# A change to a kernel

A Trainium2 kernel in raw Bass for eight cores. Each change is traced through the code before it is run; then its result is given, and at the end why.

## The inputs

From the reference program:

~~~python
D_MODEL = 1024
BATCH = 1
SEQ = 1024
DEPTH = 2
N_MIXERS = 3
ROPE_THETA = 500000.0
EPS = 1e-6
BLOCK = 128
A_HEADS = 16
A_KV_HEADS = 4
A_HEAD_DIM = D_MODEL // A_HEADS
A_ROT_DIM = A_HEAD_DIM // 4
A_WINDOW = 128
B_CONV_WIDTH = 3
C_HEADS = 16
C_NOPE_DIM = 64
C_ROPE_DIM = 32
C_V_DIM = 64
C_Q_RANK = 384
C_KV_RANK = 256
D_FF = ((8 * D_MODEL + 767) // 768) * 256
N_LAYERS_A = (DEPTH + N_MIXERS - 1) // N_MIXERS
N_LAYERS_B = (DEPTH + N_MIXERS - 2) // N_MIXERS
N_LAYERS_C = DEPTH // N_MIXERS
kernel_name = 'hybrid_swa_sink_shortconv_mla_swiglu'
_drawn_inputs = setup_inputs
def setup_inputs(seed: int = 0) -> dict:
    key = jax.random.key(seed)
    ks = jax.random.split(key, 24)
    d = D_MODEL
    out_scale = (2 * DEPTH) ** -0.5
    qkv_width = (A_HEADS + 2 * A_KV_HEADS) * A_HEAD_DIM
    dqk = C_NOPE_DIM + C_ROPE_DIM
    return {
        'x': _normal(ks[0], (BATCH, SEQ, d), 1.0),
        'positions': jax.random.randint(ks[1], (BATCH, 1), 0, 4096, dtype=jnp.int32) + jnp.arange(SEQ, dtype=jnp.int32)[None, :],
        'mix_norm': 1.0 + _normal(ks[2], (DEPTH, d), 0.02),
        'ffn_norm': 1.0 + _normal(ks[3], (DEPTH, d), 0.02),
        'a_w_qkv': _normal(ks[4], (N_LAYERS_A, d, qkv_width), d ** -0.5),
        'a_q_norm': 1.0 + _normal(ks[5], (N_LAYERS_A, A_HEAD_DIM), 0.02),
        'a_k_norm': 1.0 + _normal(ks[6], (N_LAYERS_A, A_HEAD_DIM), 0.02),
        'a_sinks': _normal(ks[7], (N_LAYERS_A, A_HEADS), 0.5),
        'a_w_o': _normal(ks[8], (N_LAYERS_A, A_HEADS * A_HEAD_DIM, d), (A_HEADS * A_HEAD_DIM) ** -0.5 * out_scale),
        'b_w_in': _normal(ks[9], (N_LAYERS_B, d, 3 * d), d ** -0.5),
        'b_conv_w': _normal(ks[10], (N_LAYERS_B, B_CONV_WIDTH, d), B_CONV_WIDTH ** -0.5),
        'b_w_out': _normal(ks[11], (N_LAYERS_B, d, d), d ** -0.5 * out_scale),
        'c_w_down': _normal(ks[12], (N_LAYERS_C, d, C_Q_RANK + C_KV_RANK + C_ROPE_DIM), d ** -0.5),
        'c_q_a_norm': 1.0 + _normal(ks[13], (N_LAYERS_C, C_Q_RANK), 0.02),
        'c_kv_a_norm': 1.0 + _normal(ks[14], (N_LAYERS_C, C_KV_RANK), 0.02),
        'c_w_q_up': _normal(ks[15], (N_LAYERS_C, C_Q_RANK, C_HEADS * dqk), C_Q_RANK ** -0.5),
        'c_w_kv_up': _normal(ks[16], (N_LAYERS_C, C_KV_RANK, C_HEADS * (C_NOPE_DIM + C_V_DIM)), C_KV_RANK ** -0.5),
        'c_q_norm': 1.0 + _normal(ks[17], (N_LAYERS_C, dqk), 0.02),
        'c_k_norm': 1.0 + _normal(ks[18], (N_LAYERS_C, dqk), 0.02),
        'c_w_o': _normal(ks[19], (N_LAYERS_C, C_HEADS * C_V_DIM, d), (C_HEADS * C_V_DIM) ** -0.5 * out_scale),
        'f_w_gate_up': _normal(ks[20], (DEPTH, d, 2 * D_FF), d ** -0.5),
        'f_w_down': _normal(ks[21], (DEPTH, D_FF, d), D_FF ** -0.5 * out_scale),
    }
def setup_inputs(seed=0):
    import zlib
    import numpy as np
    out = dict(_drawn_inputs(seed))
    spreads = {}
    factors = {'mix_norm': 3.528, 'ffn_norm': 4.784, 'a_q_norm': 8.0, 'a_k_norm': 8.0, 'a_sinks': 29.915}
    for name, (base, spread) in spreads.items():
        noise = np.random.default_rng([zlib.crc32(name.encode()), seed]).standard_normal(out[name].shape)
        drawn = base * np.exp(spread * noise) if base else spread * noise
        out[name] = jnp.asarray(drawn.astype(out[name].dtype))
    for name, factor in factors.items():
        out[name] = (out[name] * factor).astype(out[name].dtype)
    return out
~~~

## The kernel

This version passes the check below. Parts that the changes do not touch are left out, as marked.

~~~python
import concourse.bass as bass
import numpy as np
from concourse import mybir
F32 = mybir.dt.float32
F32R = mybir.dt.float32r
I32 = mybir.dt.int32
ALU = mybir.AluOpType
ACT = mybir.ActivationFunctionType
N_CORES = 8
P = 128
D = 1024
S = 1024
KT = D // P
OWN = S // N_CORES
CW = 3
HALO = CW - 1
EPS = 1e-6
FF = ((8 * D + 767) // 768) * 256
FF_TILES = FF // P
HQ, HKV, HD = 16, 4, 64
GRP = HQ // HKV
WINDOW = 128
ROT = HD // 4
THETA = 500000.0
NEG = -1e30
FULL = OWN + HALO
CTX = FULL + WINDOW
T_CTX, T_FULL, T_OWN = slice(0, CTX), slice(CTX - FULL, CTX), slice(CTX - OWN, CTX)
QB = FULL // 2
KB = QB + WINDOW - 1
KH = KB // 2
KEY0 = CTX - FULL - WINDOW + 1
KEY_TILES = [KEY0 + QB * qt + KH * kt for qt in range(2) for kt in range(2)]
PIECE = 2048
TV, TO = 2, 5
TQ = (0, 1, 3, 4)
PER_HALF = KT // 2
WARM = 4
N_UNITS = 8
GU0 = TO + 4
DN0 = GU0 + FF_TILES
CU = DN0 + FF_TILES // 2
BB = CU + KT
OUT = BB + KT // 2
GU1 = OUT + KT // 2
DN1 = GU1 + FF_TILES
N_PIECES = DN1 + FF_TILES // 2
PER_PIECE = PIECE // P
SLOTS = 13
RING = 4
AHEAD = RING
E_CU, E_BB = FF_TILES, FF_TILES + KT
MUL_FFN1, MUL_CONV = FF_TILES + KT // 2, FF_TILES
FF_PAIRS = FF_TILES // 2
G_MIX, G_FFN, G_CONV = 0, 2 * KT, 4 * KT
G_Q = G_CONV + CW * KT
G_K = G_Q + 1
G_SINK = G_K + 1
G_INV = G_SINK + 4 * N_UNITS
G_COLS = G_INV + 1
C_ID, C_PERM, C_ONE, C_HALF, C_MASK = 0, P, 2 * P, 2 * P + 1, 2 * P + 4
C_COLS = C_MASK + 2 * KB
HALF_X, HALF_W = PER_HALF * CTX, PER_HALF * 2 * P
FIRST_COLS = (HALF_W + HALF_X + G_COLS, HALF_W + HALF_X)
C_AT = (CTX + 7) // 8 * 8
SQ_STEPS = int(np.log2(KT))
ANGLE_STEPS = 12
ROUND = 1.5 * 2.0 ** 23
PI_IN = 3.1415925
PASSES = ((0, 0), (0, 1), (1, 0))
class Sums:
    def __init__(self, first, kt, stage, before, banks):
        self.first, self.kt, self.stage, self.before, self.banks = first, kt, stage, before, banks
        self.pieces = KT * kt // PER_PIECE
    def at_piece_end(self, m):
        return self.kt * (m + 1) % PER_PIECE == 0
    def ended(self, m):
        if self.at_piece_end(m):
            return True, self.first + self.kt * (m + 1) // PER_PIECE
        return False, self.before + sum(not self.at_piece_end(i) for i in range(m + 1))
    def tiles_of(self, i):
        return [m for m in range(KT) if (self.kt * (m + 1) - 1) // PER_PIECE == i]
SUMS_F0 = Sums(DN0, FF_TILES, 1, 0, (5, 6, 7))
OUT_AT = FF_TILES - KT
def parts_of(x, bits, n):
    out = []
    for _ in range(n):
        e = 2.0 ** (np.floor(np.log2(abs(x))) - bits + 1)
        out.append(np.round(x / e) * e)
        x -= out[-1]
    return out
TWO_PI = parts_of(2 * np.pi, 8, 4)
def head_of(i, t, half):
    return (2 * (i // 2) + half) * GRP + (i % 2) * 2 + t
def decoder_kernel(nc, ctx, t, out):
    base = (nc.sbuf_base + 127) // 128 * 128
    at = [0]
    def sb(name, shape, dt, over=None):
        size = int(np.prod(shape)) * 4
        offset = at[0] if over is None else over
        if over is None:
            at[0] += (size + 31) // 32 * 32
        return nc.alloc_sbuf_tensor_at(name, [P] + shape, dt, offset=int(base + offset))
    RAW = [sb(f"RAW{s}", [PIECE], F32) for s in range(SLOTS)]
    W_LO = [sb(f"W_LO{s}", [PIECE], F32R, over=4 * PIECE * s) for s in range(SLOTS)]
    W_HI = sb("W_HI", [RING, PIECE], F32R)
    first_at = []
    FIRST, XH, WK = [], [], []
# ... lines 109 to 113 left out
    GT = FIRST[0][:, HALF_W + HALF_X:HALF_W + HALF_X + G_COLS]
    xsq_at = at[0]
    XSQ = sb("XSQ", [KT, CTX], F32)
    PT = sb("PT", [3, 2, 4 * QB], F32, over=xsq_at)
    PAIR_ROW = (2 * CTX * 4 + 31) // 32 * 32
    h_at = at[0]
    H = sb("H", [KT, CTX], F32)
    HR = sb("HR", [2, KT, OWN], F32R, over=h_at)
    o_at = at[0]
    OH = sb("OH", [4, 2, FULL], F32)
    at[0] = o_at + 7424
    ROW = (CTX * 4 + 31) // 32 * 32
    ANG = sb("ANG", [2, CTX], F32, over=o_at)
    POSF, TURNS = sb("POSF", [CTX], F32, over=o_at + 3 * ROW), sb("TURNS", [CTX], F32, over=o_at + 4 * ROW)
    COS, SIN, RSB = sb("COS", [CTX], F32), sb("SIN", [CTX], F32), sb("RSB", [CTX], F32)
    TABLES = sb("TABLES", [C_AT + C_COLS], F32)
    CONST, POSI = TABLES[:, C_AT:C_AT + C_COLS], TABLES[:, 0:CTX].bitcast(I32)
    NEGS = sb("NEGS", [4 * N_UNITS], F32)
    FETCH = sb("FETCH", [1], F32)
    MH, NS = sb("MH", [12], F32), sb("NS", [2, 12], F32)
    NQ, NEGG = sb("NQ", [2], F32), sb("NEGG", [1], F32)
    KNS, QNS = sb("KNS", [2, 12], F32), sb("QNS", [4, 2, 8], F32)
    STAT = sb("STAT", [3, 5, 4], F32)
    attention = at[0]
    K2 = sb("K2", [2, CTX], F32, over=xsq_at + PAIR_ROW)
    KSQ = sb("KSQ", [2, CTX], F32, over=o_at + 5 * ROW)
    KG, K1, KR, VT = (sb(n, [2, CTX], F32) for n in "KG K1 KR VT".split())
    VTOK = sb("VTOK", [4, HKV * HD], F32, over=first_at[0])
    QSQ, Q1 = sb("QSQ", [2, 2, FULL], F32, over=first_at[1]), sb("Q1", [2, FULL], F32, over=first_at[1] + 4 * 4 * FULL)
    QG, Q2 = sb("QG", [2, 2, FULL], F32), sb("Q2", [2, FULL], F32)
    QR = sb("QR", [4, 2, FULL], F32)
    PR = sb("PR", [3, 4, KB], F32)
    at[0] = attention
    a_at = at[0]
    AR = sb("AR", [FF_TILES, 2, OWN], F32R)
    A = sb("A", [FF_TILES, FULL], F32, over=a_at)
    SUM = sb("SUM", [2, 2, FULL], F32)
    A32, SG = sb("A32", [2, 2, OWN], F32, over=first_at[0]), sb("SG", [2, 2 * OWN], F32, over=first_at[1])
    XT = sb("XT", [D], F32, over=xsq_at + PAIR_ROW)
    XSQ2 = sb("XSQ2", [D // 2], F32, over=xsq_at)
    SS = sb("SS", [2], F32)
    Y = sb("Y", [KT, OWN], F32, over=o_at)
    Z = sb("Z", [2, FULL], F32, over=first_at[1] + 2080)
    PS = nc.alloc_psum_tensor("PS", [P, 8, 512], F32)
    IDN, PERM = CONST[:, C_ID:C_ID + P], CONST[:, C_PERM:C_PERM + P]
    ONE, HALVES = CONST[:, C_ONE:C_ONE + 1], CONST[:, C_HALF:C_HALF + 2]
    def sem(name):
        return ctx.enter_context(nc.semaphore(name))
    first_in, k_used, zeros_set = [sem(f"first_in{h}") for h in range(2)], sem("k_used"), sem("zeros_set")
    stg = [sem(f"stg{s}") for s in range(SLOTS)]
    s_tables, s_out = sem("s_tables"), sem("s_out")
    w_hi, w_split, w_used = sem("w_hi"), sem("w_split"), sem("w_used")
    mh_set, ang, trig, negs = sem("mh_set"), sem("ang"), sem("trig"), sem("negs")
    n_sq, n_acc, n_ss, n_mean, n_pow, n_bc, n_rs, n_hi, n_lo = (sem("n_" + s) for s in "sq acc ss mean pow bc rs hi lo".split())
    k_g, k_sq, k_ss, k_mean, k_pow, k_bc, k_rot, k_1, k_2, k_t, k_r = (
        sem("k_" + s) for s in "g sq ss mean pow bc rot 1 2 t r".split())
    q_g, q_sq, q_ss, q_mean, q_pow, q_rot, q_1, q_2, q_r = (sem("q_" + s) for s in "g sq ss mean pow rot 1 2 r".split())
    v_ev, v_tr, v_tok = sem("v_ev"), sem("v_tr"), sem("v_tok")
    a_sc, a_ttr, a_nm, a_exp, a_den, a_inv, a_pn, a_pt, a_ptc, a_pv = (
        sem("a_" + s) for s in "sc ttr nm exp den inv pn pt ptc pv".split())
    o_out, o_sum, x_add = sem("o_out"), sem("o_sum"), sem("x_add")
    e_rs = sem("e_rs")
    silu_done, mul_done, act_hi, act_lo = sem("silu_done"), sem("mul_done"), sem("act_hi"), sem("act_lo")
    z_done, y_step, y_rs, d_done = sem("z_done"), sem("y_step"), sem("y_rs"), sem("d_done")
    xt_tr, xt_done, t_done, y_half, out_ready = sem("xt_tr"), sem("xt_done"), sem("t_done"), sem("y_half"), sem("out_ready")
    c_hi, c_lo, o_half, xt_sum, xn_tr, xt_sq = (sem(n) for n in "c_hi c_lo o_half xt_sum xn_tr xt_sq".split())
    S_BANKS, PT_BANKS, O_BANK = (0, 1), (4, 5), 6
    K_STATS, START_NORM = 2, 3
    Q_BANKS = (7, 6, 7, 3)
    OUT_BANKS = (2, 7, 3)
    OUT_TILES = (slice(0, 3), slice(3, 6), slice(6, KT))
    SETS = (0, 2, 5)
    XT_BANKS, N_BANKS = (7, 4), (4, 5)
    NORM_TOKENS = (T_CTX, T_FULL, T_FULL, T_OWN)
    NORM_GAIN = (G_MIX, G_FFN, G_MIX + KT, G_FFN + KT)
    NORM_BLOCKS = (3, 2, 2, 1)
    NORM_BANK = 4
    T_BANKS, Y_BANK = (4, 5), 6
    HALF_D = (slice(0, D // 2), slice(D // 2, D))
    KBLK = CTX // 3
    def sum_tile(k):
        return PS[:, N_BANKS[k // 2 % 2], k % 2 * P:(k % 2 + 1) * P]
    def x_of(k):
        return XH[k // PER_HALF][:, k % PER_HALF]
    def width(s):
        return s.stop - s.start
    def q_off(tile, qt):
        return tile * FULL + qt * QB
    def sync_program(sp):
        for h in range(2):
            sp.dma_start(FIRST[h][:], t[f"first{h}"]).then_inc(first_in[h], 16)
        sp.dma_start(TABLES[:], t["tables"]).then_inc(s_tables, 16)
        for p in range(N_PIECES):
            if p >= SLOTS:
                sp.wait_ge(w_used, p - SLOTS + 1)
            sp.dma_start(RAW[p % SLOTS][:], t["weights"][p]).then_inc(stg[p % SLOTS], 16)
        for h in range(2):
            sp.wait_ge(out_ready, h + 1)
            sp.dma_start(out[:, HALF_D[h]], XT[:, HALF_D[h]]).then_inc(s_out, 16)
        sp.wait_ge(s_out, 32)
    def tensor_program(pe):
        mm = nc.tensor.matmul
        def norm_stats(n):
            tok, nb = NORM_TOKENS[n], NORM_BLOCKS[n]
            w, bank = width(tok) // nb, NORM_BANK if n else START_NORM
            pe.wait_ge(n_acc, SQ_STEPS + (KT - 1) * n)
            for b in range(nb):
                c0 = tok.start + b * w
                i = mm(PS[0:w, bank, 400 + b:401 + b], XSQ[:, 0, c0:c0 + w], ONE, start=True, stop=True)
            if n == 0:
                for qt in range(2):
                    c0 = T_FULL.start + qt * QB
                    i = mm(PS[0:QB, bank, 404 + qt:405 + qt], XSQ[:, 0, c0:c0 + QB], ONE, start=True, stop=True)
            i.then_inc(n_ss, 1)
        def norm_spread(n):
            tok, nb = NORM_TOKENS[n], NORM_BLOCKS[n]
            w, bank = width(tok) // nb, NORM_BANK if n else START_NORM
            pe.wait_ge(n_pow, n + 1)
            for b in range(nb):
                i = mm(PS[:, bank, b * w:(b + 1) * w], NS[0:w, 1, b:b + 1].broadcast_to([w, P]), IDN[0:w, 0:w],
                       start=True, stop=True)
            i.then_inc(n_bc, 1)
        def product(p, bank, col, tok, fresh=None, at=0):
            n = width(tok)
            for k in range(KT):
                if fresh is not None:
                    pe.wait_ge(n_hi, KT * fresh + k + 1)
                c = k * 256 + col
                i = mm(PS[:, bank, at:at + n], RAW[p % SLOTS][:, c:c + P], H[:, k, tok], start=(k == 0), stop=(k == KT - 1))
            return i
        def down_part(sums, m, first, end, operand, n, ready):
            for k in range(first, end):
# ... lines 246 to 253 left out
                if q % PER_PIECE == PER_PIECE - 1:
                    i.then_inc(w_used, 1)
                elif k == sums.kt - 1:
                    i.then_inc(d_done, 1)
        def down(sums, operand, n, ready, first=0):
            for m in range(first, KT):
                if m >= 3:
                    pe.wait_ge(x_add, KT * sums.stage + m - 2)
                down_part(sums, m, 0, sums.kt, operand, n, ready)
        def loaded(p):
            pe.wait_ge(stg[p % SLOTS], 16 * (p // SLOTS + 1))
        def split(p):
            pe.wait_ge(w_split, p - OUT + 1)
        def keys():
            for k in range(KT):
                pe.wait_ge(n_hi, k + 1)
                if k % PER_HALF == 0:
                    pe.wait_ge(first_in[k // PER_HALF], 16)
                for tile in range(2):
                    i = mm(PS[:, tile, 0:CTX], WK[k // PER_HALF][:, k % PER_HALF, tile * P:(tile + 1) * P], H[:, k, T_CTX],
                           start=(k == 0), stop=(k == KT - 1))
            i.then_inc(k_used, 1)
        def keys_rotated():
            pe.wait_ge(s_tables, 16)
            pe.wait_ge(k_g, 1)
            for tile in range(2):
                i = mm(PS[:, PT_BANKS[tile], 0:CTX], PERM, KG[:, tile, :], start=True, stop=True)
            i.then_inc(k_rot, 1)
        def keys_stats():
            pe.wait_ge(k_sq, 1)
            for b in range(3):
                for tile in range(2):
                    c = 4 * b + 2 * tile
                    i = mm(PS[0:KBLK, K_STATS, c:c + 2], KSQ[:, tile, b * KBLK:(b + 1) * KBLK], HALVES, start=True, stop=True)
            i.then_inc(k_ss, 1)
        def keys_spread():
            pe.wait_ge(k_2, 1)
            pe.wait_ge(k_pow, 1)
            for tile in range(2):
                for b in range(3):
                    for half in range(2):
                        c = 4 * b + 2 * tile + half
                        f = KNS[0:KBLK, 1, c:c + 1].broadcast_to([KBLK, HD])
                        i = mm(PS[HD * half:HD * half + HD, PT_BANKS[tile], b * KBLK:(b + 1) * KBLK], f, IDN[0:KBLK, 0:KBLK],
                               start=True, stop=True)
            i.then_inc(k_bc, 1)
        def queries(i, tile):
            if tile == 0:
                loaded(TQ[i])
                if i == 2:
                    pe.wait_ge(q_2, 1)
                    pe.wait_ge(q_mean, 1)
                if i == 3:
                    pe.wait_ge(v_tok, 1)
            m = product(TQ[i], Q_BANKS[i], tile * P, T_FULL, at=tile * FULL)
            if tile:
                m.then_inc(w_used, 1)
        def queries_rotated(i):
            pe.wait_ge(q_g, i + 1)
            pe.wait_ge(q_sq, i + 1)
            mm(PS[:, Q_BANKS[i], 0:2 * FULL], PERM, QG[:, i % 2, :, :].rearrange("p t n -> p (t n)"),
               start=True, stop=True).then_inc(q_rot, 1)
            for qt in range(2):
                for tile in range(2):
                    c = 400 + 4 * qt + 2 * tile
                    m = mm(PS[0:QB, Q_BANKS[i], c:c + 2], QSQ[:, i % 2, tile, qt * QB:(qt + 1) * QB], HALVES, start=True, stop=True)
            m.then_inc(q_ss, 1)
        def context_values(tile):
            if tile == 0:
                loaded(TV)
                pe.wait_ge(k_mean, 1)
            else:
                pe.wait_ge(n_rs, 1)
            for k in range(KT):
                c = k * 256 + tile * P
                i = mm(PS[:, 2 + tile, 0:CTX], RAW[TV][:, c:c + P], H[:, k, T_CTX], start=(k == 0), stop=(k == KT - 1))
            if tile:
                i.then_inc(w_used, 1)
        def values_transposed():
            pe.wait_ge(v_ev, 1)
            for j, c0 in enumerate(KEY_TILES):
                for tile in range(2):
                    c = (j % 2) * 256 + tile * P
                    i = nc.tensor.transpose(PS[0:KH, 2 + j // 2, c:c + P], VT[:, tile, c0:c0 + KH], IDN)
            i.then_inc(v_tr, 1)
# ... lines 339 to 351 left out
        def probs_transposed(u):
            pe.wait_ge(a_pn, u + 1)
            if u:
                pe.wait_ge(a_ptc, u)
            for half in range(2):
                for qt in range(2):
                    for kt in range(2):
                        c = (2 * qt + kt) * QB
                        m = nc.tensor.transpose(PS[0:KH, PT_BANKS[half], c:c + QB],
                                                PR[0:QB, u % 3, 2 * half + qt, kt * KH:(kt + 1) * KH], IDN[0:QB, 0:QB])
            m.then_inc(a_pt, 1)
        def values(u):
            i, tile = u // 2, u % 2
            pe.wait_ge(a_ptc, u + 1)
            if u == 0:
                pe.wait_ge(v_tok, 1)
                pe.wait_ge(q_2, 2)
                pe.wait_ge(q_mean, 2)
            elif tile == 0:
                pe.wait_ge(o_out, i)
            for qt in range(2):
                for kt in range(2):
                    for half in range(2):
                        j, g = 2 * qt + kt, 2 * (i // 2) + half
                        m = mm(PS[HD * half:HD * half + HD, O_BANK, q_off(tile, qt):q_off(tile, qt) + QB],
                               VTOK[0:KH, j, HD * g:HD * g + HD], PT[0:KH, u % 3, half, j * QB:(j + 1) * QB],
                               start=(kt == 0), stop=(kt == 1))
            m.then_inc(a_pv, 1)
        def attended(i, first, end):
            if first == 0:
                loaded(TO + i)
                pe.wait_ge(o_out, i + 1)
            for m in range(first, end):
                b = m // 3
                if i == 0 and b and m % 3 == 0:
                    pe.wait_ge(q_2, 2 + b)
                    pe.wait_ge(q_mean, 2 + b)
                for t in range(2):
                    c, at = t * D + m * P, m % 3 * FULL
                    j = mm(PS[:, OUT_BANKS[b], at:at + FULL], RAW[(TO + i) % SLOTS][:, c:c + P], OH[:, i, t, :],
                           start=(i == 0 and t == 0 and m % 3 == 0), stop=(i == 3 and t == 1 and m in (2, 5, KT - 1)))
                if m == KT - 1:
                    j.then_inc(w_used, 1)
                elif i == 3 and m in (2, 5):
                    j.then_inc(o_sum, 1)
        pe.wait_ge(zeros_set, 1)
        zeros = PR[:, 0, :, :].rearrange("p a b -> p (a b)")
        for i in range(WARM):
            mm(PS[:, 7, :], zeros[:, 0:P], zeros[:, 0:4 * P], start=True, stop=True)
        keys()
        queries(0, 0)
        keys_rotated()
        keys_stats()
        norm_stats(0)
        queries(0, 1)
        queries(1, 0)
        queries_rotated(0)
        keys_spread()
        queries(1, 1)
        norm_spread(0)
        scores(0)
        context_values(0)
        queries_rotated(1)
        scores(1)
        context_values(1)
        probs_transposed(0)
        scores(2)
# ... lines 419 to 457 left out
        def gated(p, e, cols, tok, norm=None, between=None):
            loaded(p)
            if e >= E_BB + 3:
                pe.wait_ge(mul_done, MUL_CONV + e - E_BB - 2)
            elif e >= 3:
                pe.wait_ge(e_rs, e - 2)
            product(p, SETS[e % 3], cols[0], tok, norm)
            if between:
                between()
            product(p, SETS[e % 3] + 1, cols[1], tok).then_inc(w_used, 1)
        def own_transposed():
            pe.wait_ge(n_rs, 3)
            for m in range(KT):
                i = nc.tensor.transpose(PS[:, XT_BANKS[m // 4], m % 4 * P:(m % 4 + 1) * P], x_of(m)[:, T_OWN], IDN)
            i.then_inc(xt_tr, 1)
        def gated_tiles(first, e, count, tok, norm=None):
            for j in range(count):
                beside = (lambda: norm_stats(norm), lambda: norm_spread(norm))[j - 1] if norm and 1 <= j < 3 else None
                if norm == 2 and j == KT // 2:
                    beside = own_transposed
                gated(first + j, e + j, (0, P), tok, norm if j == 0 else None, beside)
        gated_tiles(GU0, 0, FF_TILES, T_FULL, 1)
        pe.wait_ge(e_rs, FF_TILES - 1)
        down(SUMS_F0, lambda k: A[:, k, :], FULL, lambda k: (mul_done, k + 1))
        gated_tiles(CU, E_CU, KT, T_FULL, 2)
        gated_tiles(BB, E_BB, KT // 2, T_OWN)
        def weight(p, w):
            return W_LO[p % SLOTS][:] if w else W_HI[:, (p - OUT) % RING, :]
        def sum_transposed(h):
            pe.wait_ge(xt_sum, h + 1)
            pe.wait_ge(*((xt_done, 2), (n_lo, 4))[h])
            for k in range(4 * h, 4 * h + 4):
                i = nc.tensor.transpose(sum_tile(k), XT[:, k * P:(k + 1) * P], IDN)
            i.then_inc(xn_tr, 1)
        pe.wait_ge(mul_done, MUL_CONV + 3)
        for c in range(4):
            h, p = c // 2, OUT + c
            split(p)
            for k in range(4 * (c % 2), 4 * (c % 2) + 4):
                if h == 0:
                    pe.wait_ge(c_lo, k // 2 + 1)
                for w, a in PASSES:
                    at = k % 4 * (D // 2)
                    i = mm(PS[:, Y_BANK + h, :], AR[:, OUT_AT + k, a, :], weight(p, w)[:, at:at + D // 2],
                           start=(k == 0 and (w, a) == PASSES[0]), stop=(k == KT - 1 and (w, a) == PASSES[-1]))
            i.then_inc(w_used, 1)
            if c == 2:
                sum_transposed(0)
        def inner_transposed(q):
            pe.wait_ge(mul_done, MUL_FFN1 + q + 1)
            if q == 0:
                pe.wait_ge(n_mean, 4)
            if q >= 2:
                pe.wait_ge(act_lo, q - 1)
            for f in range(2):
                i = nc.tensor.transpose(PS[:, T_BANKS[q % 2], f * P:(f + 1) * P], A32[:, q % 2, f, :], IDN)
            i.then_inc(t_done, 1)
        def pair_half(p, q, h):
            split(p)
            if q >= 4 and h == 0:
                pe.wait_ge(mul_done, MUL_FFN1 + q - 3)
            for k in range(KT // 2 * h, KT // 2 * (h + 1)):
                if q == 0:
                    pe.wait_ge(n_lo, k + 1)
                for w, a in PASSES:
                    c = 4 * P * (k % (KT // 2))
                    i = mm(PS[:, q % 4, :], HR[:, a, k, :], weight(p, w)[:, c:c + 4 * P],
                           start=(k == 0 and (w, a) == PASSES[0]), stop=(k == KT - 1 and (w, a) == PASSES[-1]))
            i.then_inc(w_used, 1)
        pair_half(GU1, 0, 0)
        sum_transposed(1)
        pair_half(GU1 + 1, 1, 0)
        pair_half(GU1 + 2, 0, 1)
        pair_half(GU1 + 3, 1, 1)
        inner_transposed(0)
        for q in range(2, FF_PAIRS):
            for h in range(2):
                pair_half(GU1 + 2 * q + h, q, h)
                if h == 0:
                    inner_transposed(q - 1)
        for n in range(FF_TILES // 2):
            p = DN1 + n
            split(p)
            last = n == FF_TILES // 2 - 1
            for f, h in [(0, 0), (1, 0), (0, 1), (1, 1)]:
                k = 2 * n + f
                pe.wait_ge(act_lo, n + 1)
                for w, a in PASSES:
                    c = f * D + h * (D // 2)
                    i = mm(PS[:, Y_BANK + h, :], AR[:, k, a, :], weight(p, w)[:, c:c + D // 2],
                           start=(k == 0 and (w, a) == PASSES[0]), stop=(k == FF_TILES - 1 and (w, a) == PASSES[-1]))
                if last and (f, h) == (1, 0):
                    i.then_inc(y_half, 1)
            i.then_inc(w_used, 1)
            if n == 0:
                inner_transposed(FF_PAIRS - 1)
    def scalar_program(act):
        def op(dst, src, f=ACT.Copy, **kw):
            return nc.scalar.activation(dst, src, f, **kw)
        def split_hi(p):
            if p >= N_PIECES:
                return
            act.wait_ge(stg[p % SLOTS], 16 * (p // SLOTS + 1))
            if p >= OUT + RING:
                act.wait_ge(w_used, p - RING + 1)
            op(W_HI[:, (p - OUT) % RING, :], RAW[p % SLOTS][:]).then_inc(w_hi, 1)
        def operand_hi(n, k):
            tok, g = NORM_TOKENS[n], NORM_GAIN[n] + k
            x = sum_tile(k) if n == 3 else x_of(k)[:, tok]
            op(HR[:, 0, k, :] if n == 3 else H[:, k, tok], x, scale=GT[:, g:g + 1]).then_inc(n_hi, 1)
        def factors(n):
            act.wait_ge(n_bc, n + 1)
            op(RSB[:, NORM_TOKENS[n]], PS[:, NORM_BANK if n else START_NORM, 0:width(NORM_TOKENS[n])]).then_inc(n_rs, 1)
        def down(sums):
            for i in range(sums.pieces):
                for m in sums.tiles_of(i):
                    act.wait_ge(x_add, KT * sums.stage + m + 1)
                    operand_hi(sums.stage + 1, m)
        act.wait_ge(mh_set, 1)
        op(FETCH[:], MH[:, 0:1])
        for h in range(2):
            act.wait_ge(first_in[h], 16)
            for k in range(PER_HALF * h, PER_HALF * (h + 1)):
                operand_hi(0, k)
        def queries_taken(i):
            act.wait_ge(w_used, TQ[i] + 1)
            if i == 0:
                act.wait_ge(negs, 2)
            if i >= 2:
                act.wait_ge(q_rot, i - 1)
                act.wait_ge(q_1, i - 1)
                act.wait_ge(q_ss, i - 1)
            q = PS[:, Q_BANKS[i], 0:2 * FULL].rearrange("p (t n) -> p t n", t=2)
            op(QG[:, i % 2, :, :], q, scale=NEGG[:]).then_inc(q_g, 1)
            op(QSQ[:, i % 2, :, :], q, ACT.Square).then_inc(q_sq, 1)
        act.wait_ge(k_used, 1)
        op(KG[:], PS[:, 0:2, 0:CTX], scale=GT[:, G_K:G_K + 1]).then_inc(k_g, 1)
        op(KSQ[:], PS[:, 0:2, 0:CTX], ACT.Square).then_inc(k_sq, 1)
# ... lines 596 to 602 left out
        def values_taken():
            act.wait_ge(v_tr, 1)
            op(VTOK[0:KH, :, :].rearrange("p (a b) n -> p a (b n)", a=2), PS[0:KH, 2:4, :]).then_inc(v_tok, 1)
        def exponentials(u):
            act.wait_ge(a_nm, u + 1)
            for j in range(4):
                op(PR[0:QB, u % 3, j, :], PR[0:QB, u % 3, j, :], ACT.Exp, scale=-1.0, bias=STAT[0:QB, u % 3, 0, j:j + 1],
                   accum_out=STAT[0:QB, u % 3, 2, j:j + 1])
            op(STAT[0:QB, u % 3, 3, :], STAT[0:QB, u % 3, 1, :], ACT.Exp).then_inc(a_exp, 1)
        def probs_taken(u):
            act.wait_ge(a_pt, u + 1)
            if u >= 3:
                act.wait_ge(a_pv, u - 2)
            op(PT[0:KH, u % 3, :, :], PS[0:KH, PT_BANKS[0]:PT_BANKS[1] + 1, 0:4 * QB]).then_inc(a_ptc, 1)
        def out_taken(i):
            act.wait_ge(a_pv, 2 * i + 2)
            op(OH[:, i, :, :], PS[:, O_BANK, 0:2 * FULL].rearrange("p (t n) -> p t n", t=2)).then_inc(o_out, 1)
# ... lines 620 to 654 left out
        def first_tap(j):
            act.wait_ge(z_done, j + 1)
            if j:
                act.wait_ge(y_step, CW * j)
            op(Y[:, j, :], Z[:, j % 2, 0:OWN], scale=GT[:, G_CONV + j:G_CONV + j + 1]).then_inc(y_step, 1)
        for j in range(KT):
# ... lines 661 to 664 left out
            if j == KT // 2 + 1:
                act.wait_ge(xt_tr, 1)
                for h in range(2):
                    op(XT[:, HALF_D[h]], PS[:, XT_BANKS[h], :]).then_inc(xt_done, 1)
            if j >= KT - 2:
                split_hi(OUT + j - (KT - 2))
        first_tap(KT - 1)
        def conv_hi(c):
            act.wait_ge(mul_done, MUL_CONV + c + 1)
            op(AR[:, OUT_AT + 2 * c:OUT_AT + 2 * c + 2, 0, :], A[:, 2 * c:2 * c + 2, 0:OWN]).then_inc(c_hi, 1)
        def sum_squared(h):
            act.wait_ge(xt_sum, h + 1)
            op(XSQ2[:], XT[:, HALF_D[h]], ACT.Square, scale=D ** -0.5, accum_out=SS[:, h:h + 1]).then_inc(xt_sq, 1)
        def normed_hi(h):
            act.wait_ge(xn_tr, h + 1)
            for k in range(4 * h, 4 * h + 4):
                operand_hi(3, k)
        split_hi(OUT + 2)
        conv_hi(0)
        split_hi(OUT + 3)
        conv_hi(1)
        conv_hi(2)
        conv_hi(3)
        split_hi(GU1)
        split_hi(GU1 + 1)
        sum_squared(0)
        normed_hi(0)
        split_hi(GU1 + 2)
        split_hi(GU1 + 3)
        normed_hi(1)
        sum_squared(1)
        def transposed_hi(q):
            act.wait_ge(t_done, q + 1)
            op(AR[:, 2 * q:2 * q + 2, 0, :], PS[:, T_BANKS[q % 2], 0:2 * P].rearrange("p (f n) -> p f n", f=2)).then_inc(act_hi, 1)
        act.wait_ge(n_pow, 4)
        for q in range(FF_PAIRS):
            p = GU1 + 2 * q
            if q:
                split_hi(p + AHEAD)
                transposed_hi(q - 1)
            act.wait_ge(w_used, p + (2 if q else 3))
            if q >= 2:
                act.wait_ge(mul_done, MUL_FFN1 + q - 1)
            op(SG[:, q % 2, :], PS[:, q % 4, 0:2 * P], ACT.Silu, scale=NS[:, 1, 0:1]).then_inc(silu_done, 1)
            if q == 0:
                split_hi(p + AHEAD)
            split_hi(p + 1 + AHEAD)
        for n in range(FF_TILES // 2):
            split_hi(DN1 + n + AHEAD)
            if n == 0:
                transposed_hi(FF_PAIRS - 1)
    def vector_program(dve):
        tt, ts, stt = nc.vector.tensor_tensor, nc.vector.tensor_scalar, nc.vector.scalar_tensor_tensor
        def split_lo(p):
            if p >= N_PIECES:
                return
            dve.wait_ge(w_hi, p - OUT + 1)
            tt(W_LO[p % SLOTS][:], RAW[p % SLOTS][:], W_HI[:, (p - OUT) % RING, :].bitcast(F32), ALU.subtract).then_inc(w_split, 1)
        def norm_mean(n):
            nb = NORM_BLOCKS[n]
            w = width(NORM_TOKENS[n]) // nb
            dve.wait_ge(n_ss, n + 1)
            bank = NORM_BANK if n else START_NORM
            i = ts(NS[0:w, 0, 0:nb], PS[0:w, bank, 400:400 + nb], 1.0 / D, EPS, ALU.mult, ALU.add)
            if n == 0:
                i = ts(NQ[0:QB, :], PS[0:QB, bank, 404:406], 1.0 / D, EPS, ALU.mult, ALU.add)
            i.then_inc(n_mean, 1)
        def operand_lo(k):
            g = NORM_GAIN[3] + k
            dve.wait_ge(n_hi, KT * 3 + k // 2 * 2 + 2)
            stt(HR[:, 1, k, :], sum_tile(k), GT[:, g:g + 1], HR[:, 0, k, :].bitcast(F32), ALU.mult, ALU.subtract).then_inc(n_lo, 1)
        dve.wait_ge(first_in[0], 16)
        ts(NEGS[:], GT[:, G_SINK:G_SINK + 4 * N_UNITS], -1.0, None, ALU.mult).then_inc(negs, 1)
        ts(NEGG[:], GT[:, G_Q:G_Q + 1], -1.0, None, ALU.mult).then_inc(negs, 1)
        r, quarter = ANG[:, 0, :], ANG[:, 1, :]
        reduction = [lambda: nc.vector.tensor_copy(POSF[:], POSI[:]),
                     lambda: ts(r, POSF[:], GT[:, G_INV:G_INV + 1], None, ALU.mult),
                     lambda: ts(TURNS[:], r, 1 / (2 * np.pi), None, ALU.mult),
                     lambda: ts(TURNS[:], TURNS[:], ROUND, None, ALU.add),
                     lambda: ts(TURNS[:], TURNS[:], -ROUND, None, ALU.add)]
        for part in TWO_PI:
            reduction.append(lambda part=part: stt(r, TURNS[:], -float(part), r, ALU.mult, ALU.add))
# ... lines 747 to 750 left out
        def reduce_angles():
            for i in range(ANGLE_STEPS):
                if i:
                    dve.wait_ge(ang, i)
                reduction[i]().then_inc(ang, 1)
# ... lines 756 to 758 left out
        while half > 1:
# ... lines 760 to 762 left out
            else:
                dve.wait_ge(n_acc, int(np.log2(KT // half)) - 1)
            tt(XSQ[:, 0:half, :], XSQ[:, 0:half, :], XSQ[:, half:2 * half, :], ALU.add).then_inc(n_acc, 1)
        def keys_sine():
            dve.wait_ge(trig, 2)
            dve.wait_ge(k_rot, 1)
            tt(K2[:], PS[:, PT_BANKS[0]:PT_BANKS[1] + 1, 0:CTX], SIN[:].unsqueeze(1).broadcast_to([P, 2, CTX]),
               ALU.mult).then_inc(k_2, 1)
        def keys_mean():
            dve.wait_ge(n_mean, 1)
            dve.wait_ge(k_ss, 1)
            by_block = "p (b c) -> p b c"
            stt(KNS[0:KBLK, 0, :].rearrange(by_block, b=3), NS[0:KBLK, 0, 0:3].unsqueeze(2).broadcast_to([KBLK, 3, 4]), HD * EPS,
                PS[0:KBLK, K_STATS, 0:12].rearrange(by_block, b=3), ALU.mult, ALU.add).then_inc(k_mean, 1)
        def keys_added():
            dve.wait_ge(k_1, 1)
            dve.wait_ge(k_2, 1)
            tt(K1[:], K1[:], K2[:], ALU.add).then_inc(k_t, 1)
        def keys_normed():
            dve.wait_ge(k_t, 1)
            dve.wait_ge(k_bc, 1)
            stt(KR[:], K1[:], float(HD ** 0.5), PS[:, PT_BANKS[0]:PT_BANKS[1] + 1, 0:CTX], ALU.mult, ALU.mult).then_inc(k_r, 1)
        def queries_sine(i):
            dve.wait_ge(q_ss, i + 1)
            if i:
                dve.wait_ge(q_r, i)
            tt(Q2[:], PS[:, Q_BANKS[i], 0:2 * FULL].rearrange("p (t n) -> p t n", t=2),
               SIN[:, T_FULL].unsqueeze(1).broadcast_to([P, 2, FULL]), ALU.mult).then_inc(q_2, 1)
        def queries_mean(i):
            by_block = "p (b c) -> p b c"
            stt(QNS[0:QB, i, 0, :].rearrange(by_block, b=2), NQ[0:QB, :].unsqueeze(2).broadcast_to([QB, 2, 4]), HD * EPS,
                PS[0:QB, Q_BANKS[i], 400:408].rearrange(by_block, b=2), ALU.mult, ALU.add).then_inc(q_mean, 1)
        def queries_added(i):
            dve.wait_ge(q_1, i + 1)
            dve.wait_ge(q_2, i + 1)
            tt(QR[:, i, :, :], Q1[:], Q2[:], ALU.add).then_inc(q_r, 1)
        def queries_finished(i):
            queries_sine(i)
            queries_mean(i)
            queries_added(i)
        def context_scaled():
            dve.wait_ge(w_used, TV + 1)
            dve.wait_ge(n_rs, 1)
            tt(VT[:], PS[:, 2:4, 0:CTX], RSB[:].unsqueeze(1).broadcast_to([P, 2, CTX]), ALU.mult).then_inc(v_ev, 1)
        keys_sine()
        norm_mean(0)
# ... lines 809 to 812 left out
        def masked(u):
# ... lines 814 to 826 left out
            dve.wait_ge(a_ttr, 4 * (u + 1))
            tt(STAT[0:QB, u % 3, 1, :], STAT[0:QB, u % 3, 0, :], NEGS[0:QB, 4 * u:4 * u + 4], ALU.subtract).then_inc(a_nm, 1)
        def denominators(u):
            dve.wait_ge(a_exp, u + 1)
            tt(STAT[0:QB, u % 3, 2, :], STAT[0:QB, u % 3, 2, :], STAT[0:QB, u % 3, 3, :], ALU.add).then_inc(a_den, 1)
            dve.wait_ge(a_den, u + 1)
            nc.vector.reciprocal(STAT[0:QB, u % 3, 4, :], STAT[0:QB, u % 3, 2, :]).then_inc(a_inv, 1)
# ... lines 834 to 850 left out
        def down(sums, tok):
            n = width(tok)
            for i in range(sums.pieces):
                for m in sums.tiles_of(i):
                    piece_ended, count = sums.ended(m)
                    dve.wait_ge(w_used if piece_ended else d_done, count)
                    tt(x_of(m)[:, tok], x_of(m)[:, tok], PS[:, sums.banks[m % 3], 0:n], ALU.add).then_inc(x_add, 1)
        def scaled(p, e, norm=None):
            if norm:
                dve.wait_ge(n_rs, norm + 1)
            dve.wait_ge(w_used, p + 1)
            tt(SUM[:, e % 2, :, :], PS[:, SETS[e % 3]:SETS[e % 3] + 2, 0:FULL],
               RSB[:, T_FULL].unsqueeze(1).broadcast_to([P, 2, FULL]), ALU.mult).then_inc(e_rs, 1)
        for b, tiles in enumerate(OUT_TILES):
            dve.wait_ge(*((o_sum, 1), (o_sum, 2), (w_used, TO + 4))[b])
            for h in range(2):
                ms = [m for m in range(tiles.start, tiles.stop) if m // PER_HALF == h]
                if ms:
                    x = XH[h][:, ms[0] % PER_HALF:ms[-1] % PER_HALF + 1, T_FULL]
                    at, n = ms[0] % 3 * FULL, len(ms)
                    tt(x, x, PS[:, OUT_BANKS[b], at:at + n * FULL].rearrange("p (m n) -> p m n", n=FULL), ALU.add).then_inc(x_add, n)
        norm_mean(1)
        for j in range(FF_TILES):
            if j >= 2:
                dve.wait_ge(mul_done, j - 1)
            scaled(GU0 + j, j, 1 if j == 0 else None)
            dve.wait_ge(silu_done, j + 1)
            tt(A[:, j, :], SG[:, j % 2, 0:FULL], SUM[:, j % 2, 1, :], ALU.mult).then_inc(mul_done, 1)
        down(SUMS_F0, T_FULL)
        norm_mean(2)
        def taps(j):
            for i in range(1, CW):
                dve.wait_ge(y_step, CW * j + i)
                tap = GT[:, G_CONV + i * KT + j:G_CONV + i * KT + j + 1]
                stt(Y[:, j, :], Z[:, j % 2, i:i + OWN], tap, Y[:, j, :], ALU.mult, ALU.add).then_inc(y_step, 1)
        for j in range(KT):
            if j >= 2:
                dve.wait_ge(z_done, j - 1)
            scaled(CU + j, E_CU + j, 2 if j == 0 else None)
            if j:
                taps(j - 1)
            if j >= KT - 2:
                split_lo(OUT + j - (KT - 2))
        def conv_lo(c):
            dve.wait_ge(c_hi, c + 1)
            tt(AR[:, OUT_AT + 2 * c:OUT_AT + 2 * c + 2, 1, :], A[:, 2 * c:2 * c + 2, 0:OWN],
               AR[:, OUT_AT + 2 * c:OUT_AT + 2 * c + 2, 0, :].bitcast(F32), ALU.subtract).then_inc(c_lo, 1)
        for c in range(KT // 2):
            if c == 0:
                taps(KT - 1)
            dve.wait_ge(w_used, BB + c + 1)
            dve.wait_ge(y_rs, 2 * c + 2)
            b = SETS[(E_BB + c) % 3]
            tt(A[:, 2 * c:2 * c + 2, 0:OWN], PS[:, b:b + 2, 0:OWN], Y[:, 2 * c:2 * c + 2, :], ALU.mult).then_inc(mul_done, 1)
            if c < 2:
                split_lo(OUT + 2 + c)
            conv_lo(c)
        def summed(h):
            dve.wait_ge(w_used, OUT + 2 * h + 2)
            tt(XT[:, HALF_D[h]], XT[:, HALF_D[h]], PS[:, Y_BANK + h, :], ALU.add).then_inc(xt_sum, 1)
        dve.wait_ge(xt_done, 2)
        split_lo(GU1)
        summed(0)
        for k in range(4):
            operand_lo(k)
        split_lo(GU1 + 1)
        summed(1)
        split_lo(GU1 + 2)
        for k in range(4, KT):
            operand_lo(k)
        split_lo(GU1 + 3)
        dve.wait_ge(xt_sq, 2)
        ts(NS[:, 0, 0:1], SS[:, 0:1], SS[:, 1:2], EPS, ALU.add, ALU.add).then_inc(n_mean, 1)
        def transposed_lo(q):
            dve.wait_ge(act_hi, q + 1)
            tt(AR[:, 2 * q:2 * q + 2, 1, :], PS[:, T_BANKS[q % 2], 0:2 * P].rearrange("p (f n) -> p f n", f=2),
               AR[:, 2 * q:2 * q + 2, 0, :].bitcast(F32), ALU.subtract).then_inc(act_lo, 1)
        for q in range(FF_PAIRS):
            p = GU1 + 2 * q
            if q:
                split_lo(p + AHEAD)
                transposed_lo(q - 1)
            dve.wait_ge(silu_done, FF_TILES + q + 1)
            if q >= 2:
                dve.wait_ge(t_done, q - 1)
            stt(A32[:, q % 2, :, :].rearrange("p f n -> p (f n)"), PS[:, q % 4, 2 * P:4 * P], NS[:, 1, 0:1], SG[:, q % 2, :],
                ALU.mult, ALU.mult).then_inc(mul_done, 1)
            if q == 0:
                split_lo(p + AHEAD)
            split_lo(p + 1 + AHEAD)
        for n in range(FF_TILES // 2):
            split_lo(DN1 + n + AHEAD)
            if n == 0:
                transposed_lo(FF_PAIRS - 1)
        for h in range(2):
            dve.wait_ge(*((y_half, 1), (w_used, N_PIECES))[h])
            tt(XT[:, HALF_D[h]], XT[:, HALF_D[h]], PS[:, Y_BANK + h, :], ALU.add).then_inc(out_ready, 1)
    def pool_program(pool):
        tt, ts = nc.gpsimd.tensor_tensor, nc.gpsimd.tensor_scalar
        nc.gpsimd.memset(PR[:, 0, 0:3, :], 0.0).then_inc(zeros_set, 1)
        nc.gpsimd.memset(MH[:], -0.5).then_inc(mh_set, 1)
        pool.wait_ge(mh_set, 1)
        def squares(n, k):
            tok = NORM_TOKENS[n]
            tt(XSQ[:, k, tok], x_of(k)[:, tok], x_of(k)[:, tok], ALU.mult).then_inc(n_sq, 1)
        def norm_pow(n):
            nb = NORM_BLOCKS[n]
            w = width(NORM_TOKENS[n]) // nb
            pool.wait_ge(n_mean, n + 1)
            tt(NS[0:w, 1, 0:nb], NS[0:w, 0, 0:nb], MH[0:w, 0:nb], ALU.pow).then_inc(n_pow, 1)
        for h in range(2):
            pool.wait_ge(first_in[h], 16)
            for k in range(PER_HALF * h, PER_HALF * (h + 1)):
                squares(0, k)
        def queries_cosine(i):
            pool.wait_ge(q_g, i + 1)
            if i:
                pool.wait_ge(q_r, i)
            tt(Q1[:], QG[:, i % 2, :, :], COS[:, T_FULL].unsqueeze(1).broadcast_to([P, 2, FULL]), ALU.mult).then_inc(q_1, 1)
        def queries_power(i):
            pool.wait_ge(q_mean, i + 1)
            tt(QNS[0:QB, i, 1, :], QNS[0:QB, i, 0, :], MH[0:QB, 0:8], ALU.pow).then_inc(q_pow, 1)
        def normed(u):
            pool.wait_ge(a_inv, u + 1)
            tt(PR[0:QB, u % 3, :, :], PR[0:QB, u % 3, :, :], STAT[0:QB, u % 3, 4, :].unsqueeze(2).broadcast_to([QB, 4, KB]),
               ALU.mult).then_inc(a_pn, 1)
        pool.wait_ge(k_g, 1)
        pool.wait_ge(trig, 2)
        tt(K1[:], KG[:], COS[:].unsqueeze(1).broadcast_to([P, 2, CTX]), ALU.mult).then_inc(k_1, 1)
        pool.wait_ge(k_mean, 1)
        tt(KNS[0:KBLK, 1, :], KNS[0:KBLK, 0, :], MH[0:KBLK, :], ALU.pow).then_inc(k_pow, 1)
        queries_cosine(0)
        norm_pow(0)
# ... lines 984 to 996 left out
        def down_squares(stage):
            n, tok = stage + 1, NORM_TOKENS[stage + 1]
            for m in range(KT):
                pool.wait_ge(x_add, KT * stage + m + 1)
                squares(n, m)
                if m:
                    pool.wait_ge(n_sq, KT * n + m + 1)
                    if m > 1:
                        pool.wait_ge(n_acc, SQ_STEPS + (KT - 1) * (n - 1) + m - 1)
                    tt(XSQ[:, 0, tok], XSQ[:, 0, tok], XSQ[:, m, tok], ALU.add).then_inc(n_acc, 1)
            norm_pow(stage + 1)
        down_squares(0)
        down_squares(1)
        def conv_scaled(j):
            pool.wait_ge(y_step, CW * (j + 1))
            tt(Y[:, j, :], Y[:, j, :], RSB[:, T_OWN], ALU.mult).then_inc(y_rs, 1)
        for j in range(KT):
            e = E_CU + j
            pool.wait_ge(e_rs, e + 1)
            if j >= 2:
                pool.wait_ge(y_step, CW * (j - 1))
            tt(Z[:, j % 2, :], SUM[:, e % 2, 0, :], SUM[:, e % 2, 1, :], ALU.mult).then_inc(z_done, 1)
            if j:
                conv_scaled(j - 1)
# ... lines 1021 to 1028 left out
def by_rows(w):
    return w.reshape(-1, P, w.shape[1]).transpose(1, 0, 2).reshape(P, -1)
def in_turn(w):
    tiles = w.reshape(-1, P, KT, P).transpose(1, 2, 0, 3).reshape(P, -1)
    return list(tiles.reshape(P, -1, PIECE).transpose(1, 0, 2))
def weight_pieces(a_w_qkv, a_w_o, b_w_in, b_w_out, f_w_gate_up, f_w_down):
    pieces = [None] * N_PIECES
    def cols(w, at, n):
        return w[:, at:at + n]
    wqkv, wo, win, wout = a_w_qkv[0], a_w_o[0], b_w_in[0], b_w_out[0]
# ... lines 1039 to 1051 left out
        at = (GU1 + q, GU1 + q + 2) if q < 2 else (GU1 + 2 * q, GU1 + 2 * q + 1)
# ... lines 1053 to 1063 left out
def frequencies():
    c = np.zeros((P, 1), np.float32)
    inv = np.float32(THETA) ** (-np.arange(0, ROT, 2, dtype=np.float32) / np.float32(ROT))
    for head in range(0, P, HD):
        c[head:head + ROT, 0] = np.tile(inv, 2)
    return c
# ... lines 1070 to 1084 left out
def kernel(x, positions, mix_norm, ffn_norm, a_w_qkv, a_q_norm, a_k_norm, a_sinks, a_w_o, b_w_in, b_conv_w, b_w_out,
# ... lines 1086 to 1092 left out
    twice = lambda a: np.tile(asnp(a)[0], 2)[:, None]
    sinks = [asnp(a_sinks)[0, head_of(u // 2, u % 2, half)] for u in range(N_UNITS) for half in range(2) for _ in range(2)]
    params = np.concatenate([by_part(mix_norm), by_part(ffn_norm), by_part(b_conv_w), twice(a_q_norm), twice(a_k_norm),
                             np.tile(np.stack(sinks)[None, :], (P, 1)), frequencies()], 1)
    before = CTX - OWN
# ... lines 1098 to 1112 left out
    tensors = {name: nc.dram_tensor("in_" + name, a.shape, mybir.dt.from_np(a.dtype), kind="ExternalInput").ap()
               for name, a in maps[0].items()}
    out = nc.dram_tensor("out_x", (OWN, D), F32, kind="ExternalOutput").ap()
# ... lines 1116 to 1121 left out
~~~

## The check

Each version is built for the chip and then run in the instruction-level simulator with its race detector on. The run must end, and the outputs must be finite and agree with the reference within bounds. A version can fail by a data race, a semaphore race, a deadlock, NaN or inf, wrong values, a read of memory that it has not written, or a refusal by the build. The simulator fills memory that was never written with NaN and refuses most reads of bytes that still belong to an earlier tile.

## Change 1, to the kernel above

~~~diff
--- before.py
+++ after.py
@@ -35,7 +35,7 @@
 TV, TO = 2, 5
 TQ = (0, 1, 3, 4)
 PER_HALF = KT // 2
-WARM = 4
+EARLY = 4
 N_UNITS = 8
 GU0 = TO + 4
 DN0 = GU0 + FF_TILES
@@ -46,8 +46,8 @@
 DN1 = GU1 + FF_TILES
 N_PIECES = DN1 + FF_TILES // 2
 PER_PIECE = PIECE // P
-SLOTS = 13
-RING = 4
+SLOTS = 12
+RING = 5
 AHEAD = RING
 E_CU, E_BB = FF_TILES, FF_TILES + KT
 MUL_FFN1, MUL_CONV = FF_TILES + KT // 2, FF_TILES
@@ -159,7 +159,7 @@
     ONE, HALVES = CONST[:, C_ONE:C_ONE + 1], CONST[:, C_HALF:C_HALF + 2]
     def sem(name):
         return ctx.enter_context(nc.semaphore(name))
-    first_in, k_used, zeros_set = [sem(f"first_in{h}") for h in range(2)], sem("k_used"), sem("zeros_set")
+    first_in, k_used = [sem(f"first_in{h}") for h in range(2)], sem("k_used")
     stg = [sem(f"stg{s}") for s in range(SLOTS)]
     s_tables, s_out = sem("s_tables"), sem("s_out")
     w_hi, w_split, w_used = sem("w_hi"), sem("w_split"), sem("w_used")
@@ -190,6 +190,7 @@
     NORM_BANK = 4
     T_BANKS, Y_BANK = (4, 5), 6
     HALF_D = (slice(0, D // 2), slice(D // 2, D))
+    OUT_D = (slice(0, D // 2), slice(D // 2, 3 * D // 4), slice(3 * D // 4, D))
     KBLK = CTX // 3
     def sum_tile(k):
         return PS[:, N_BANKS[k // 2 % 2], k % 2 * P:(k % 2 + 1) * P]
@@ -206,11 +207,13 @@
         for p in range(N_PIECES):
             if p >= SLOTS:
                 sp.wait_ge(w_used, p - SLOTS + 1)
+            elif p >= EARLY:
+                sp.wait_ge(w_used, p - EARLY + 1)
             sp.dma_start(RAW[p % SLOTS][:], t["weights"][p]).then_inc(stg[p % SLOTS], 16)
-        for h in range(2):
-            sp.wait_ge(out_ready, h + 1)
-            sp.dma_start(out[:, HALF_D[h]], XT[:, HALF_D[h]]).then_inc(s_out, 16)
-        sp.wait_ge(s_out, 32)
+        for i, part in enumerate(OUT_D):
+            sp.wait_ge(out_ready, i + 1)
+            sp.dma_start(out[:, part], XT[:, part]).then_inc(s_out, 16)
+        sp.wait_ge(s_out, 48)
     def tensor_program(pe):
         mm = nc.tensor.matmul
         def norm_stats(n):
@@ -394,10 +397,6 @@
                     j.then_inc(w_used, 1)
                 elif i == 3 and m in (2, 5):
                     j.then_inc(o_sum, 1)
-        pe.wait_ge(zeros_set, 1)
-        zeros = PR[:, 0, :, :].rearrange("p a b -> p (a b)")
-        for i in range(WARM):
-            mm(PS[:, 7, :], zeros[:, 0:P], zeros[:, 0:4 * P], start=True, stop=True)
         keys()
         queries(0, 0)
         keys_rotated()
@@ -539,14 +538,16 @@
             p = DN1 + n
             split(p)
             last = n == FF_TILES // 2 - 1
-            for f, h in [(0, 0), (1, 0), (0, 1), (1, 1)]:
-                k = 2 * n + f
-                pe.wait_ge(act_lo, n + 1)
-                for w, a in PASSES:
-                    c = f * D + h * (D // 2)
-                    i = mm(PS[:, Y_BANK + h, :], AR[:, k, a, :], weight(p, w)[:, c:c + D // 2],
-                           start=(k == 0 and (w, a) == PASSES[0]), stop=(k == FF_TILES - 1 and (w, a) == PASSES[-1]))
-                if last and (f, h) == (1, 0):
+            pe.wait_ge(act_lo, n + 1)
+            for part in OUT_D if last else HALF_D:
+                for f in range(2):
+                    for w, a in PASSES:
+                        c = f * D + part.start
+                        bank, at = Y_BANK + part.start // (D // 2), part.start % (D // 2)
+                        i = mm(PS[:, bank, at:at + width(part)], AR[:, 2 * n + f, a, :], weight(p, w)[:, c:c + width(part)],
+                               start=(n == 0 and f == 0 and (w, a) == PASSES[0]),
+                               stop=(last and f == 1 and (w, a) == PASSES[-1] and part.stop % (D // 2) == 0))
+                if last and part.stop < D:
                     i.then_inc(y_half, 1)
             i.then_inc(w_used, 1)
             if n == 0:
@@ -700,13 +701,14 @@
         for q in range(FF_PAIRS):
             p = GU1 + 2 * q
             if q:
-                split_hi(p + AHEAD)
+                if q > 1:
+                    split_hi(p + AHEAD)
                 transposed_hi(q - 1)
             act.wait_ge(w_used, p + (2 if q else 3))
             if q >= 2:
                 act.wait_ge(mul_done, MUL_FFN1 + q - 1)
             op(SG[:, q % 2, :], PS[:, q % 4, 0:2 * P], ACT.Silu, scale=NS[:, 1, 0:1]).then_inc(silu_done, 1)
-            if q == 0:
+            if q < 2:
                 split_hi(p + AHEAD)
             split_hi(p + 1 + AHEAD)
         for n in range(FF_TILES // 2):
@@ -928,26 +930,27 @@
         for q in range(FF_PAIRS):
             p = GU1 + 2 * q
             if q:
-                split_lo(p + AHEAD)
+                if q > 1:
+                    split_lo(p + AHEAD)
                 transposed_lo(q - 1)
             dve.wait_ge(silu_done, FF_TILES + q + 1)
             if q >= 2:
                 dve.wait_ge(t_done, q - 1)
             stt(A32[:, q % 2, :, :].rearrange("p f n -> p (f n)"), PS[:, q % 4, 2 * P:4 * P], NS[:, 1, 0:1], SG[:, q % 2, :],
                 ALU.mult, ALU.mult).then_inc(mul_done, 1)
-            if q == 0:
+            if q < 2:
                 split_lo(p + AHEAD)
             split_lo(p + 1 + AHEAD)
         for n in range(FF_TILES // 2):
             split_lo(DN1 + n + AHEAD)
             if n == 0:
                 transposed_lo(FF_PAIRS - 1)
-        for h in range(2):
-            dve.wait_ge(*((y_half, 1), (w_used, N_PIECES))[h])
-            tt(XT[:, HALF_D[h]], XT[:, HALF_D[h]], PS[:, Y_BANK + h, :], ALU.add).then_inc(out_ready, 1)
+        for i, part in enumerate(OUT_D):
+            dve.wait_ge(*((y_half, 1), (y_half, 2), (w_used, N_PIECES))[i])
+            at = part.start % (D // 2)
+            tt(XT[:, part], XT[:, part], PS[:, Y_BANK + part.start // (D // 2), at:at + width(part)], ALU.add).then_inc(out_ready, 1)
     def pool_program(pool):
         tt, ts = nc.gpsimd.tensor_tensor, nc.gpsimd.tensor_scalar
-        nc.gpsimd.memset(PR[:, 0, 0:3, :], 0.0).then_inc(zeros_set, 1)
         nc.gpsimd.memset(MH[:], -0.5).then_inc(mh_set, 1)
         pool.wait_ge(mh_set, 1)
         def squares(n, k):
~~~

### Trace

1. The hunks in order.
 - `WARM` becomes `EARLY = 4`.
 - `SLOTS` 13 to 12, `RING` 4 to 5, and so `AHEAD` 5: RAW/W_LO slots, W_HI ring, every split call using `AHEAD`.
 - Semaphore `zeros_set` removed.
 - `OUT_D` added: columns 0:512, 512:768, 768:1024.
 - SP: pieces 4 to 11 get a `w_used` wait; the output leaves in three DMAs, `s_out` 48.
 - PE: warm matmuls on bank 7 removed.
 - PE: the final down product loops over `OUT_D` in its last trip; `y_half` rises twice.
 - ACT and DVE: the first split of trip q=1 moves behind the SILU and the multiply.
 - DVE: final adds follow `OUT_D`, `out_ready` 3.
 - Pool: memset of PR removed.

2. Constants: FF_TILES=22, GU0=9, DN0=31, CU=42, BB=50, OUT=54, GU1=58, DN1=80, N_PIECES=91. RAW loses 8192 bytes per partition and W_HI gains 8192, so space is unchanged.

3. Can `EARLY` stall the loads? Piece 4 waits for `w_used` 1, piece 7 for 4, piece 11 for 8. Piece 12 waits for 1 by the `SLOTS` branch, already passed in SP order. PE uses pieces in index order, and piece p waits only for use of p-4. Piece 3 has no wait. No cycle.

4. Removed warm block: did another wait or value rest on it? The `zeros_set` wait guarded only the `zeros` matmuls. `keys()` has its own waits on `n_hi` and `first_in`. Bank 7 gets its first product from `queries(0, 0)` with `start=(k == 0)`. The PR writers in `masked` are left out; the printed exponentials read PR after `a_nm`. `MH` keeps its memset and `mh_set`. Nothing printed needed the zeros.

5. Slot reuse with 12 slots: the DMA of piece p waits for `w_used` p-11, so piece p-12 has been used. `loaded`, `split_hi` and `weight` all take `p % SLOTS`. Ring reuse: `split_hi(59)` writes ring slot 0 (piece 54's) after `w_used` 55. PE's use of 54 came after `w_split`, so DVE's read of that ring slot is also behind it. The guard itself is right.

6. Which pieces does ACT split? Printed calls: `split_hi(OUT + j - (KT - 2))` for j=6,7 gives 54 and 55; then `OUT + 2`, `OUT + 3`, `GU1` to `GU1 + 3` give 56 to 61. Trip q=0, p=58: `if q < 2: split_hi(p + AHEAD)` gives 63, and `split_hi(p + 1 + AHEAD)` gives 64. Trip q=1, p=60: 65 and 66. Trip q=2: 67 and 68. Trip q=10, p=78: 83 and 84. The down loop begins at 85 and reaches 90 at n=5. Is 62 anywhere? With `AHEAD` 4 trip q=0 gave 62 and 63; the prologue still ends at 61. Piece 62 is never split on ACT. DVE's list is the same: 54 to 61, then 63, 64. The diff adds no call in the left-out regions.

7. Does PE stop at 62? After piece 61, `w_hi` and `w_split` stand at 8. `split_hi(63)` waits for `w_used` 59 and `split_hi(64)` for 60, both met, so `w_hi` becomes 10. `split_lo(63)` waits for `w_hi` 63-54+1=10, met, and raises `w_split` to 9. PE's `pair_half(GU1 + 4, 2, 0)` calls `split(62)`, which waits for exactly 9. It passes on the increment that belongs to 63.

8. What does PE then read? `weight(62, 0)` is `W_HI[:, 8 % 5]`, ring slot 3, last written for piece 57. `weight(62, 1)` is `W_LO[62 % 12]`, slot 2, whose bytes are RAW[2] as filled by the DMA of piece 62. That DMA raises `stg[2]` to 96. Who waits for 96? Only `split_hi(62)` would, and it does not exist. ACT's waits for 61 and 63 are on `stg[1]` and `stg[3]`. The Trainium skill's DMA page says completion is not FIFO per issuing engine. No wait on `stg[2]` at 96 stands between the DMA write into slot 2 and PE's read of it. The values would also be wrong: old high parts and an unsplit piece.

9. Does the run hang before that? SILU q=0 waits for `w_used` 61, met after piece 60; PE's `inner_transposed(0)` needs `mul_done` of q=0, which DVE issues before `split_lo(63)`. `split_lo(64)` waits for `w_hi` 11, supplied by `split_hi(65)` after SILU q=1 at `w_used` 62. The read of 62 is reached.

10. Later: ACT issues 36 splits in total (37 pieces from 54 to 90, less one). `split_lo(90)` waits for `w_hi` 90-54+1=37, which never comes; `w_split` ends at 35 and PE waits for 36 at `split(89)`. That hang is certain too, but far behind piece 62. In addition, the DMA of 74 raises `stg[2]` although no engine has waited for it at 96.

11. Final product, for completeness. The last trip covers 0:512 in bank 6, 512:768 in bank 7 columns 0:256, and 768:1024 in bank 7 columns 256:512. `start` occurs only at n=0 with full halves, so accumulation is kept. `y_half` rises after the first two parts, and DVE waits 1, 2, then `w_used` 91. At `y_half` 2 DVE reads bank 7 while PE is still writing bank 7's upper columns. The Trainium skill's PSUM page says TensorE writes and VectorE reads in one bank and quadrant collide even at disjoint columns. This is a second conflict, possible but beyond the hang. The output DMAs match `out_ready` 1, 2, 3 and 48.

12. Weighing: the skipped piece 62 decides. The first effect met is PE's read of slot 2 with nothing ordering it against the DMA of piece 62; the hang at the tail and wrong numbers follow. A data race is the forecast, with a deadlock report the nearest alternative.

Verdict before the run: it fails with a data race (chance of passing: 3 in 100).

### Result

The version read memory that it had not written, or went out of bounds.

~~~text
RuntimeError: Attempt to read data for sbuf tensor W_LO2_63 (id: 20) accessed memory that's potentially conflicting with
  - RAW2_51 (line 103, 
~~~

## Trying a fix

Steps 6 to 8 found this: piece 62 is split nowhere. The message's W_LO2 is slot 2, 62 % 12, which PE reads through weight(62, 1); RAW2 is the same memory, written by the DMA of piece 62. Both prologues stop one piece short of AHEAD = 5.

~~~diff
--- before.py
+++ after.py
@@ -693,4 +693,5 @@
         split_hi(GU1 + 2)
         split_hi(GU1 + 3)
+        split_hi(GU1 + 4)
         normed_hi(1)
         sum_squared(1)
@@ -922,4 +923,5 @@
             operand_lo(k)
         split_lo(GU1 + 3)
+        split_lo(GU1 + 4)
         dve.wait_ge(xt_sq, 2)
         ts(NS[:, 0, 0:1], SS[:, 0:1], SS[:, 1:2], EPS, ALU.add, ALU.add).then_inc(n_mean, 1)
~~~

Pieces 54 to 90 now give 37 splits in order on both engines. The new high split waits for `w_used` 58, which PE supplies after piece 57 without needing later ACT work, so no cycle arises. It also waits for `stg[2]` 96. Memory is unchanged. The remaining risk is the final product, where DVE reads half of bank 7 while PE writes the rest; a check by bytes accepts that, one by bank would not. Chance of passing: 83 in 100.

The patched version stopped with an error in the simulator.

~~~text
RuntimeError: Attempt to read from psum tensor PS but that data is in the middle of an accumulation group. 
~~~

### A second try, on top of the first

The `W_LO2`/`RAW2` conflict is gone; another fault that it hid now shows. The message names only `PS` and an open accumulation group. The change's final loop fits it: for 512:768 `part.stop % (D // 2)` is 256, so `stop` is false, yet `y_half` rises to 2 and DVE reads those columns. Only 768:1024 closes bank 7, afterwards. `attended` shows that one stop closes a whole bank's group, so an earlier stop would leave the last quarter adding to a closed group. The last quarter needs its own bank from n=0. Bank 3 serves: its last product is q=7, and `inner_transposed(9)` waits for `mul_done` of q=9, past both engines' reads. This also ends step 11's overlap, while three output parts remain.

~~~diff
--- before.py
+++ after.py
@@ -192,4 +192,5 @@
     HALF_D = (slice(0, D // 2), slice(D // 2, D))
     OUT_D = (slice(0, D // 2), slice(D // 2, 3 * D // 4), slice(3 * D // 4, D))
+    SUM_BANKS = (Y_BANK, Y_BANK + 1, 3)
     KBLK = CTX // 3
     def sum_tile(k):
@@ -540,12 +541,11 @@
             last = n == FF_TILES // 2 - 1
             pe.wait_ge(act_lo, n + 1)
-            for part in OUT_D if last else HALF_D:
+            for part, bank in zip(OUT_D, SUM_BANKS):
                 for f in range(2):
                     for w, a in PASSES:
                         c = f * D + part.start
-                        bank, at = Y_BANK + part.start // (D // 2), part.start % (D // 2)
-                        i = mm(PS[:, bank, at:at + width(part)], AR[:, 2 * n + f, a, :], weight(p, w)[:, c:c + width(part)],
+                        i = mm(PS[:, bank, 0:width(part)], AR[:, 2 * n + f, a, :], weight(p, w)[:, c:c + width(part)],
                                start=(n == 0 and f == 0 and (w, a) == PASSES[0]),
-                               stop=(last and f == 1 and (w, a) == PASSES[-1] and part.stop % (D // 2) == 0))
+                               stop=(last and f == 1 and (w, a) == PASSES[-1]))
                 if last and part.stop < D:
                     i.then_inc(y_half, 1)
@@ -950,6 +950,5 @@
         for i, part in enumerate(OUT_D):
             dve.wait_ge(*((y_half, 1), (y_half, 2), (w_used, N_PIECES))[i])
-            at = part.start % (D // 2)
-            tt(XT[:, part], XT[:, part], PS[:, Y_BANK + part.start // (D // 2), at:at + width(part)], ALU.add).then_inc(out_ready, 1)
+            tt(XT[:, part], XT[:, part], PS[:, SUM_BANKS[i], 0:width(part)], ALU.add).then_inc(out_ready, 1)
     def pool_program(pool):
         tt, ts = nc.gpsimd.tensor_tensor, nc.gpsimd.tensor_scalar
~~~

Each output part now has one bank, one start at n=0 and one stop in the last trip, before the count that DVE waits for. Bank 3 is idle throughout the down product, as banks 4 and 5 take the last transposes. Every trip now issues three column parts, so the instruction count grows, but the columns and the addition order stay. The remaining risk is a further fault that the earlier errors hid. Chance of passing: 88 in 100.

The patched version passed the check.

The run confirms both repairs together; the patched version was not run on a chip. The two added splits close the gap on ACT and DVE, and the separate banks let each output part close before DVE reads it. The first try's "a check by bytes accepts that" was wrong: the two parts share no bytes, yet the read was refused because bank 7's group was open. The patch cures both faults and keeps the ring of 5 and the three output parts. It gives up bank 3 and the last-trip-only split: each earlier trip now issues three column parts instead of two. That an earlier stop in bank 7 would fail was not tested.

## Why change 1 failed

The rule stated with the check decides the first fault: most reads of bytes that still belong to another tensor are refused. Slot 2 had never been written under its low-part name, since the splits made by then had written slots 6 to 11, 0, 1 and 3. Before the change, `AHEAD` 4 matched a prologue that ended at 61, so trip q=0 took 62 and 63.

The second rule is shown by the next run: PSUM may not be read while its accumulation group is open. Before the change each half had its own bank, and its last matmul carried `stop` before the count that DVE waited for.

A chip would be harmed too (not run): piece 57's high parts and an unsplit piece would enter the sums, then `split_lo(90)` would wait for a 37th `w_hi` increment that never comes. The Trainium skill's PSUM page allows a synchronised read inside a group, but not DVE reading bank 7 while PE writes it in the same quadrants.

The trace in hindsight. Steps 6 to 8 reach the cause and their counts hold: `w_split` 9, ring slot 3, `stg[2]` 96. Step 12 went wrong at "The first effect met is PE's read of slot 2 with nothing ordering it against the DMA of piece 62". It forecast a race and left out the ownership refusal. Step 8 asked who filled the bytes, but not under which name. There is indeed no wait on `stg[2]` for 96, but that was not what was reported. "A deadlock report the nearest alternative" was also misplaced: that hang needs PE to reach `split(89)`, long after this read.

Step 11 stopped at bank 7 being read while it is written. It checked `start` for the three parts but not `stop`. Reading the `stop` expression for 512:768 gives false, so nothing orders the read at `y_half` 2 after the matmul that closes bank 7's group, and a read that comes before it is refused.

To carry over. When a look-ahead constant changes, list the piece numbers that the prologue and the first loop trips produce and look for a gap. When a skipped writer used an aliased name, find under which name the bytes were last written before choosing between a race and a refused read. When a sum is read in parts, check that the `stop` of its bank comes before each read, as the simulator asks, and that TensorE does not write that bank during the read, as a chip asks.
